# A change to a kernel

A Trainium2 kernel in raw Bass. Each change is traced through the code before it is run; then its result is given, and at the end why.

## The inputs

From the reference program:

~~~python
D_MODEL = 2048
BATCH = 1
SEQ = 256
DEPTH = 1
HEAD_DIM = 64
N_MIX_HEADS = D_MODEL // HEAD_DIM
A_HEADS = 3 * N_MIX_HEADS // 8
B_GROUPS = N_MIX_HEADS // 4
C_HEADS = N_MIX_HEADS - A_HEADS - B_GROUPS
A_WIDTH = A_HEADS * HEAD_DIM
B_WIDTH = B_GROUPS * HEAD_DIM
C_WIDTH = C_HEADS * HEAD_DIM
D_MIX = A_WIDTH + B_WIDTH + C_WIDTH
DILATED_PATTERNS = ((128, 1), (512, 4), (2048, 16))
BLOCK = 128
REL_BUCKETS = 32
REL_MAX_DISTANCE = 2048
CHUNK = 128
W_LORA = 64
A_LORA = 64
G_LORA = 256
C_LORA = W_LORA + A_LORA + G_LORA
C_IN_COLS = 3 * C_WIDTH + C_LORA
RWKV_GN_EPS = 64e-5
MEM_TOKENS = 256
MEM_HEADS = 4
MEM_HEAD_DIM = 128
MEM_INNER = MEM_HEADS * MEM_HEAD_DIM
D_FF = 5632
CONV_WIDTH = 3
IN_COLS = 3 * A_WIDTH + 2 * B_WIDTH + C_IN_COLS
NORM_EPS = 1e-6
NEG_INF = -1e30
DEPTH_2 = 2
GRID_W = 64
CTX_LEN = 256
D_MIX_2 = D_MODEL
D_CONV = D_MIX_2 // 4
D_ATTN = D_MIX_2 // 2
D_POOL = D_MIX_2 // 4
N_HEADS = 8
V_DIM = D_ATTN // N_HEADS
QK_DIM = V_DIM // 2
def setup_inputs(seed=0):
    out = dict(first_inputs(seed))
    for name, value in second_inputs(seed + 1).items():
        if name != "x":
            out[name + "_2"] = value
    return out
def setup_inputs(seed=0):
    import zlib
    import numpy as np
    out = dict(_drawn_inputs(seed))
    spreads = {}
    factors = {'rwkv_a0': 2.91,
     'rwkv_k_k': 38.327,
     'rwkv_ln_bias': 8.0,
     'ffn_conv_b': 6.769,
     'ctx_2': 4.477,
     'c_ctx_2': 2.921,
     'lam_q1_2': 8.0,
     'lam_k1_2': 8.0,
     'lam_q2_2': 64.0,
     'lam_k2_2': 64.0,
     'subln_g_2': 57.28,
     'pool_scale_2': 46.123}
    for name, (base, spread) in spreads.items():
        noise = np.random.default_rng([zlib.crc32(name.encode()), seed]).standard_normal(out[name].shape)
        drawn = base * np.exp(spread * noise) if base else spread * noise
        out[name] = jnp.asarray(drawn.astype(out[name].dtype))
    for name, factor in factors.items():
        out[name] = (out[name] * factor).astype(out[name].dtype)
    return out
~~~

## The kernel

This version passes the check below. Parts that the changes do not touch are left out, as marked.

~~~python
import math
from contextlib import ExitStack
import numpy as np
import concourse.bass as bass
from concourse import mybir
F32 = mybir.dt.float32
F32R = mybir.dt.float32r
ACT = mybir.ActivationFunctionType
ALU = mybir.AluOpType
AX = mybir.AxisListType
P = 128
T = 256
D = 2048
KC = D // P
HEAD = 64
A_TILES, B_TILES, C_TILES = 6, 4, 6
A_HEADS = 12
# ... lines 18 to 21 left out
SLOTS = 4
SLOT = KC * P
DOWN = FT // 4
RMS1_EPS, GN_EPS, RMS2_EPS, LN2_EPS = 1e-6, 64e-5, 1e-5, 1e-5
# ... lines 26 to 31 left out
TILE0, SLAB0 = {}, {}
_t = _s = 0
for _name, _nt, _ns in STAGES:
# ... lines 35 to 41 stand in the diff
    SPLIT0[_name], RHS0[_name] = _n - _first, 4 * _i
    _n += _nt
VECS = [("g", 96), ("gmem", 16), ("ga", 6), ("gsn", 4), ("gso", 4), ("mulo", 3), ("rw", 6 * 16), ("convf", 88 * 4),
# ... lines 45 to 96 left out
def build(nc, d):
    with ExitStack() as ctx:
# ... lines 99 to 104 left out
        class Memory:
# ... lines 106 to 110 left out
            def __getitem__(self, index):
                rows, c = index
# ... lines 113 to 116 left out
        with ExitStack() as first:
            arena = Memory(first, "_f32", F32)
        arena_r = Memory(ctx, "_f32r", F32R)
        bk = [ctx.enter_context(nc.psum_tensor(f"bank{i}", [P, 512], F32)) for i in range(8)]
        class Area:
            def __init__(self, start, size):
                self.start, self.at, self.end = start, start, start + size
            def take(self, n):
                self.at += n
                assert self.at <= self.end, (self.at, self.end)
                return arena[:, self.at - n:self.at]
        def tiles(ap, n=T):
            return ap.rearrange("p (t n) -> p t n", n=n)
# ... lines 130 to 132 left out
        x_all, h_all, y_all = whole.take(2 * KC * T), whole.take(2 * KC * T), whole.take(2 * KC * T)
        Z_AT = whole.at
        z_all = whole.take(48 * T)
        slot = [ring[:, i * SLOT:(i + 1) * SLOT] for i in range(SLOTS)]
        X, H, Y = ([tiles(a[:, s * KC * T:(s + 1) * KC * T]) for s in range(2)] for a in (x_all, h_all, y_all))
# ... lines 138 to 140 left out
        Z = tiles(z_all)
        HI_AT = whole.at
# ... lines 143 to 145 left out
        class Split:
            def __init__(self, full, hi, lo):
                def view(mem, start, streams):
                    a = mem[:, start:start + streams * KC * T]
                    return a.rearrange("p (s t n) -> p t s n", s=streams, n=T)
                (f_at, n), (h_at, _), (l_at, _) = full, hi, lo
                self.full, self.hi, self.lo = view(arena, f_at, n), view(arena_r, h_at, n), view(arena_r, l_at, n)
                self.hi_f = self.hi.bitcast(F32)
        kbase = whole.take(2 * P)
        ident, ones = kbase[:, 0:P], kbase[:, P:2 * P]
        vecs = whole.take(NV)
        def vec(name):
            o, n = VOFF[name]
            return vecs[:, o:o + n]
        MOD = whole.take(96 * 2).rearrange("p (t s) -> p t s", s=2)
# ... lines 161 to 164 left out
        w_in_slot = [sem(f"w_in_slot{i}") for i in range(SLOTS)]
        gemm_done, gemm_free = sem("gemm_done"), sem("gemm_free")
        sq_ready, sum_ready, var_ready, std_ready, stat_ready = (
            sem(n) for n in ("sq_ready", "sum_ready", "var_ready", "std_ready", "stat_ready"))
# ... lines 169 to 173 left out
        def S(name):
            if name not in named:
                named[name] = sem(name)
            return named[name]
        class Chain:
            def __init__(self, eng, semaphore):
                self.eng, self.sem, self.base, self.i, self.per, self.n = eng, semaphore, 0, None, 0, 0
            def __call__(self, ins):
                self.n += 1
                ins.then_inc(self.sem, 1)
                self.eng.wait_ge(self.sem, self.base + self.n if self.i is None else self.i * self.per + (self.base + self.n))
            def loop(self, i, per):
                self.base, self.i, self.per, self.n = self.base + self.n, i, per, 0
            def end(self, times):
                assert self.n == self.per, f"{self.n} steps in the loop's body, {self.per} said"
                self.base, self.i, self.n = self.base + self.per * times, None, 0
# ... lines 190 to 200 left out
        def at(view, i):
            if isinstance(i, int):
                return view[:, i, :]
# ... lines 204 to 217 stand in the diff
        h1 = Area(H0_AT + KC * T, KC * T)
        G = tiles(h1.take(A_HEADS * T))
        g_line = h1.take(384)
        y1 = Area(Y1_AT, KC * T)
        kmix = y1.take(512)
        sgu_w = tiles(y1.take(8 * P), P)
# ... lines 224 to 248 stand in the diff
        lora_g = [rs.take(T), rs.take(T)]
        rinv, omka = rs.take(T), rs.take(1)
# ... lines 251 to 284 left out
        def _(sp):
# ... lines 286 to 298 left out
            for name, nt, ns in STAGES:
# ... lines 300 to 302 left out
                def load(k, at):
                    sp.dma_start(slot[(s0 + k) % SLOTS][:, 0:size],
                                 src[at, :, :].rearrange("a p n -> p (a n)") if not isinstance(at, int) else src[at, :, :]
                                 ).then_inc(w_in_slot[(s0 + k) % SLOTS], 16)
# ... lines 307 to 324 left out
            sp.dma_start(d["out"], x_all[:, 0:KC * T]).then_inc(S("stored"), 16)
            sp.wait_ge(S("stored"), 16)
        @block.gpsimd
        def _(pool):
            def load(dst, src, name):
                pool.dma_start(dst, src).then_inc(S(name), 16)
# ... lines 331 to 338 left out
            pool.dma_start(d["skew"].rearrange("(h p n) -> h p n", p=P, n=384),
                           g_line[0:A_HEADS, :].rearrange("h (a n) -> h a n", a=1).to_broadcast([A_HEADS, P, 384])
# ... lines 341 to 348 stand in the diff
                load(c_rows[:, s, :], d["c_rows"][s:s + 1, :].to_broadcast([P, D]), "c_loaded")
            for n in range(2):
# ... lines 351 to 358 left out
            for layer in range(2):
# ... lines 360 to 362 left out
                pool.dma_start(d["x_save"][:, 0:w], x_all[:, 0:w]).then_inc(S("x_saved"), 16)
                pool.wait_ge(S("x_saved"), 16 * (layer + 1))
                pool.wait_ge(gemm_done, TILE0[f"in2{layer}"] + 24)
# ... lines 366 to 371 left out
        def _(pe):
            mm = nc.tensor.matmul
            sums, all_sums = [0], [0]
            def colsum(buf, n, width, after=None):
                if all_sums[0]:
                    pe.wait_ge(S("sum_read"), all_sums[0])
                all_sums[0] += 1
                if after:
                    pe.wait_ge(gemm_free, TILE0[after] + TILES[after])
                else:
                    sums[0] += 1
                    pe.wait_ge(sq_ready, sums[0])
                for k in range(n):
                    last = mm(bk[7][:, 0:width], ones, buf[:, k], start=(k == 0), stop=(k == n - 1))
                last.then_inc(sum_ready, 1)
# ... lines 387 to 404 left out
            def gemm3(name, first=0, n=None):
# ... lines 406 to 410 left out
                def tile(j, i, opening=False):
                    pe.wait_ge(w_split, i * 4 + (p0 + j + 1))
                    if not (isinstance(i, int) and t0 + 4 * i + j < banks):
                        pe.wait_ge(gemm_free, i * 4 + (t0 + j + 1 - banks))
# ... lines 415 to 422 left out
                    last.then_inc(gemm_done, 1)
# ... lines 424 to 432 left out
            mm(bk[2][0:A_HEADS, 0:384], vec("table")[0:33, :], kmix[0:33, 0:384], start=True, stop=True
               ).then_inc(S("line_mm"), 1)
# ... lines 435 to 484 stand in the diff
                mm(bk[2][:, T:2 * T], upg[:, 0:P], lora[1], start=True, stop=True)
# ... lines 486 to 493 stand in the diff
                    both = zr[:, t].rearrange("p two n -> p (two n)")
                    mm(bk[4 + m][:, 0:T], b_pad[hd][:, t * P:(t + 1) * P], both, start=True, stop=True)
                    mm(bk[4 + m][:, T:2 * T], k_pad[hd][:, t * P:(t + 1) * P], both, start=True, stop=True)
# ... lines 497 to 502 stand in the diff
                def four(bank, lhs, rhs, last_of=False):
                    for m in range(4):
                        last = mm(bk[bank][:, m * P:(m + 1) * P], lhs[:, m, :], rhs[:, m, :], start=True, stop=True)
# ... lines 506 to 511 stand in the diff
                four(2, m_at, m_a)
                four(3, m_a, m_at, True)
# ... lines 514 to 545 left out
                for m in range(4):
                    t, hd, c = m // 2, m % 2, slice(64 * (m % 2), 64 * (m % 2) + 64)
                    mm(bk[4][:, t * P + 64 * hd:t * P + 64 * hd + 64], prod[m][:, 2 * P:3 * P], tok_vz[:, 0, t, c],
# ... lines 549 to 560 stand in the diff
                    t, o = c // 2, 64 * (c % 2)
# ... lines 562 to 569 left out
                for m in range(4):
                    t, c = m // 2, slice(64 * (m % 2), 64 * (m % 2) + 64)
# ... lines 572 to 581 stand in the diff
            gemm3("out1")
            gemm3("kv")
# ... lines 584 to 605 left out
            for n in range(16):
                s = SLAB0["wo"] + n // 4
                pe.wait_ge(w_in_slot[s % SLOTS], 16 * (s // SLOTS + 1))
# ... lines 609 to 706 left out
        def _(act):
# ... lines 708 to 713 left out
            def root(w=T):
                std()
                f(stat[:, 0:w], stat[:, 0:w], ACT.Sqrt).then_inc(std_ready, 1)
            def high(name, t, i=0):
                s, p = SLAB0[name] + t, SPLIT0[name] + t
                act.wait_ge(w_in_slot[s % SLOTS], (i + (s // SLOTS + 1)) * 16)
                for half in (slice(0, SLOT // 2), slice(SLOT // 2, SLOT)):
                    act.copy(w_hi[p % 2][:, half], slot[s % SLOTS][:, half]).then_inc(w_high, 1)
# ... lines 722 to 726 left out
            def evac(name, dst, func=ACT.Copy, width=T, first=0, n=None, squares=None, view=None, ahead=True, then=()):
                n = TILES[name] if n is None else n
                t0 = TILE0[name] + first
                def tile(j, i, split=ahead):
                    act.wait_ge(gemm_done, i * 4 + (t0 + j + 1))
                    if split:
                        high(name, first + j + 2, i)
                    b = bk[(t0 + j) % 2][:, 0:width]
                    if view:
                        b = b.rearrange("p (s n) -> p s n", n=view)
                    last = f(dst(i * 4 + j), b, func)
                    if squares is not None:
                        last = f(at(squares, i * 4 + j), b, ACT.Square)
                    last.then_inc(gemm_free, 1)
                if not ahead:
                    turns(act, n, tile)
                    return
                turns(act, n - 2, tile)
                for m in range(2):
                    j = n - 2 + m
                    if m < len(then):
                        act.wait_ge(gemm_done, t0 + j + 1)
                        high(*then[m])
                    tile(j, 0, False)
            act.wait_ge(loaded, 48)
            f(h_all[:, 0:KC * T], x_all[:, 0:KC * T], ACT.Square).then_inc(sq_ready, 1)
            act.wait_ge(S("lam_mm"), 1)
            f(lam[:, 4:8], bk[3][:, 0:4], ACT.Exp).then_inc(S("lam_exp"), 1)
            high("in1", 0)
# ... lines 756 to 785 stand in the diff
            f(lora_g[1], Z[:, 46, :], ACT.Sigmoid)
            act.copy(lora[1][64:P, :], Z[64:P, 44, :]).then_inc(S("rw_lora"), 1)
            act.wait_ge(S("rwkv_loaded"), 32)
            with act.Fori(0, C_TILES) as i:
                act.wait_ge(S("rw_y"), i + 1)
                act.copy(upg, at(ups, i)).then_inc(S("rw_up"), 1)
# ... lines 792 to 795 left out
                act.copy(gv, bk[3][:, 0:T]).then_inc(S("rw_sig"), 1)
                act.wait_ge(S("rw_kkss"), i + 1)
                f(rinv, bk[4][:, 0:T], ACT.Sqrt).then_inc(S("rw_kkn"), 1)
                act.wait_ge(S("rw_cs"), i + 1)
# ... lines 800 to 808 stand in the diff
                act.wait_ge(S("rw_nv"), i + 1)
# ... lines 810 to 816 stand in the diff
            act.wait_ge(S("mem_loaded"), 16)
# ... lines 818 to 823 stand in the diff
            evac("out1", lambda t: at(Z, t), squares=H[0], then=(("kv", 0), ("kv", 1)))
            evac("kv", lambda t: at(Z, t + 16), then=(("q", 0), ("q", 1)))
            root()
            act.wait_ge(x_ready, 1)
            f(h_all[:, 0:KC * T], x_all[:, 0:KC * T], ACT.Square).then_inc(sq_ready, 1)
# ... lines 829 to 831 left out
            act.wait_ge(gemm_free, TILE0["q"] + 4)
            act.sem_inc(S("c_out"), 1)
            with act.Fori(0, MEM_HEADS) as i:
                act.wait_ge(S("c_out"), i + 1)
                act.copy(c_q, at(Z, i + 24))
                act.copy(c_v, at(Z, i + 20)).then_inc(S("c_stage"), 1)
                act.wait_ge(S("c_vt"), i + 1)
                act.copy(c_vt, bk[3][:, 0:T].rearrange("p (t n) -> p t n", n=P)).then_inc(S("c_vtok"), 1)
                act.wait_ge(S("c_max"), i + 1)
                for t in range(2):
                    last = f(c_p[:, t, :], bk[2][:, t * T:(t + 1) * T], ACT.Exp, scale=P ** -0.5,
                             bias=c_nm[:, t:t + 1], accum_out=c_den[:, t:t + 1])
                last.then_inc(S("c_exp"), 1)
                act.wait_ge(S("c_pt"), i + 1)
                act.copy(c_pt.rearrange("p t n -> p (t n)"), bk[4][:, :]).then_inc(S("c_ptok"), 1)
                act.wait_ge(S("c_o"), i + 1)
                act.copy(at(Y[0], i), bk[5][:, 0:T]).then_inc(S("c_out"), 1)
            for n in range(16):
                act.wait_ge(gemm_done, TILE0["wo"] + n + 1)
# ... lines 851 to 863 left out
            def up(j, i, ahead=True):
# ... lines 865 to 960 left out
        def _(dve):
# ... lines 962 to 964 left out
            def stt(out, in0, scalar, in1, op0=ALU.mult, op1=ALU.mult):
                return v.scalar_tensor_tensor(out, in0, scalar, in1, op0, op1)
            def tt(out, in0, in1, op=ALU.mult):
                return v.tensor_tensor(out, in0, in1, op)
            def ts(out, in0, s1, s2=None, op0=ALU.mult, op1=ALU.add):
                if s2 is None:
                    return v.tensor_scalar(out, in0, s1, None, op0)
                return v.tensor_scalar(out, in0, s1, s2, op0, op1)
            def wait_sum():
                counts["sum"] += 1
                dve.wait_ge(sum_ready, counts["sum"])
            def rstd(n, eps, w=T):
                wait_sum()
                ts(stat[:, 0:w], bk[7][:, 0:w], 1.0 / n, eps).then_inc(var_ready, 1)
                counts["std"] += 1
                dve.wait_ge(std_ready, counts["std"])
                dve.sem_inc(S("sum_read"), 1)
                step(v.reciprocal(stat[:, 0:w], stat[:, 0:w]))
            def spread(ap, times):
                one = ap.rearrange("p (a n) -> p a n", a=1)
                return one.to_broadcast([P, times, ap.shape[1]]) if times > 1 else one
            def normed(dst, src, gain, n):
                for k in range(n):
                    last = stt(dst[:, k, :], src[:, k, :], gain[:, k:k + 1], stat[:, 0:T])
                return last
# ... lines 990 to 995 left out
            def low(name, t, i=0, halves=(0, 1)):
                s, p = SLAB0[name] + t, SPLIT0[name] + t
                for m in halves:
                    half = slice(m * SLOT // 2, (m + 1) * SLOT // 2)
                    dve.wait_ge(w_high, i * 8 + (2 * p + m + 1))
                    last = tt(w_lo[s % SLOTS][:, half], slot[s % SLOTS][:, half], w_hi[p % 2].bitcast(F32)[:, half], ALU.subtract)
                if m:
                    last.then_inc(w_split, 1)
            def lows(name, first, n):
                turns(dve, n, lambda j, i: low(name, first + j, i))
# ... lines 1006 to 1020 left out
            tt(lam[:, 0:4], vec("lamq"), vec("lamk")).then_inc(S("lam_prod"), 1)
            dve.wait_ge(S("lam_prod"), 1)
            dve.wait_ge(S("line_mm"), 1)
            v.tensor_copy(g_line[0:A_HEADS, :], bk[2][0:A_HEADS, 0:384]).then_inc(S("line_ready"), 1)
            dve.wait_ge(S("lam_exp"), 1)
            step(tt(lam[:, 8:10], lam[:, 4:6], lam[:, 6:8], ALU.subtract))
            for layer in range(2):
# ... lines 1028 to 1030 left out
                step(ts(sub, sub, 1.0 - init))
            rstd(D, RMS1_EPS)
# ... lines 1033 to 1088 stand in the diff
                step(ts(tmp[:, 0:1], z[:, 0:1], -1.0))
                step(stt(z, tmp, vec("mulo")[:, n:n + 1], z, op1=ALU.add))
            v.memset(lora[0], 0.0)
# ... lines 1092 to 1098 stand in the diff
            rwv = vec("rw").rearrange("p (g n) -> p g n", n=16)
            dve.sem_inc(S("rw_y"), 1)
            with dve.Fori(0, C_TILES) as i:
                step.loop(i, 26)
                step(v.tensor_copy(gp, at(rwv, i)))
                v.tensor_scalar(omka, gp[:, KA:KA + 1], -1.0, 1.0, ALU.mult, ALU.add).then_inc(S("rw_gp"), 1)
# ... lines 1105 to 1110 left out
                tt(tmp, kn, kn).then_inc(S("rw_kksq"), 1)
# ... lines 1112 to 1120 left out
                stt(bonus, r_, gp[:, RK:RK + 1], k_).then_inc(S("rw_bonus"), 1)
# ... lines 1122 to 1128 left out
                for hd in range(2):
                    rows = slice(64 * hd, 64 * hd + 64)
# ... lines 1131 to 1155 left out
                v.tensor_copy(flat(m_p2), bk[2][:, :]).then_inc(S("inv_dve"), 1)
# ... lines 1157 to 1164 left out
                v.tensor_copy(flat(m_t), bk[5][:, :]).then_inc(S("inv_dve"), 1)
                multiplied(6)
                v.tensor_copy(flat(m_p4t), bk[2][:, :]).then_inc(S("inv_dve"), 1)
# ... lines 1168 to 1171 left out
                v.tensor_copy(flat(m_p4t), bk[2][:, :]).then_inc(S("inv_dve"), 1)
# ... lines 1173 to 1175 left out
                v.tensor_copy(nv_.rearrange("p t n -> p (t n)"), bk[4][:, 0:T]).then_inc(S("rw_nvr"), 1)
                dve.wait_ge(S("rw_tnv"), i + 1)
                v.tensor_copy(w0_.rearrange("p t n -> p (t n)"), bk[2][:, 0:T]).then_inc(S("rw_w0"), 1)
                dve.wait_ge(S("rw_w0"), i + 1)
                for c in range(4):
                    t, rows = c // 2, slice(64 * (c % 2), 64 * (c % 2) + 64)
                    dve.wait_ge(S("ch_u"), i * 4 + (c + 1))
                    tt(u_[rows, t, :], bk[3][rows, t * P:(t + 1) * P], w0_[rows, t, :], ALU.add).then_inc(S("ch_U"), 1)
# ... lines 1184 to 1190 left out
                tt(yy, bk[4][:, 0:T], yy, ALU.add).then_inc(S("gn"), 1)
# ... lines 1192 to 1195 left out
                ts(rinv, bk[3][:, 0:T], 1.0 / HEAD, GN_EPS).then_inc(S("gn_var"), 1)
# ... lines 1197 to 1200 left out
                step(tt(tmp, bk[5][:, 0:T], v_))
                step(tt(yy, yy, tmp, ALU.add))
# ... lines 1203 to 1208 stand in the diff
            step(normed(Y[0][:, 6:10], Y[0][:, 6:10], vec("gso"), 4))
            dve.sem_inc(rhs_made, 4)
            for q in range(4):
                rhs_low("out1", q)
            rstd(D, RMS1_EPS)
            rhs_made_and_split("kv", norm_quarter(H[1], X[1], vec("gmem")))
            lows("out1", 2, 14)
            low("kv", 0)
            low("kv", 1)
# ... lines 1218 to 1223 stand in the diff
            lows("q", 2, 2)
            with dve.Fori(0, MEM_HEADS) as i:
# ... lines 1226 to 1228 left out
                ts(c_nm, c_nm, P ** -0.5).then_inc(S("c_max"), 1)
# ... lines 1230 to 1241 left out
            def modulation(u, c, i, base=0):
# ... lines 1243 to 1247 left out
                v.scalar_tensor_tensor(mod_junk, mod_w[u], 1.0, c_rows[:, c, :], ALU.mult, ALU.mult,
                                       accum_out=macc[:, 2 * u + c:2 * u + c + 1]).then_inc(done, 1)
# ... lines 1250 to 1255 left out
            def up(j, i, ahead=True):
# ... lines 1257 to 1280 left out
            for layer in range(2):
                part = MOD[:, layer * 48 + 16:layer * 48 + 32, :]
# ... lines 1283 to 1294 left out
            for layer in range(2):
# ... lines 1296 to 1416 left out
                dve.sem_inc(sq_ready, 1)
# ... lines 1418 to 1422 left out
                dve.sem_inc(S("sum_read"), 1)
                dve.sem_inc(S("centred"), 1)
# ... lines 1425 to 1431 left out
                if layer == 0:
                    for s in range(2):
                        step(modulate(1, s))
                    dve.sem_inc(rhs_made, 4)
                    dve.sem_inc(h_ready, 1)
            dve.sem_inc(S("result"), 1)
def tiled(w, chunks):
    k, n = w.shape
# ... lines 1440 to 1445 stand in the diff
    conv = [[p, 8 + p, 4 + p, 12 + p] for p in range(4)]
    return [qkv + sum(gates, []) + sum(conv, []), qkv + sum((g + c for g, c in zip(gates, conv)), [])]
def kernel(**a):
# ... lines 1449 to 1469 left out
    up = tiled(a["ffn_w_up"][0], KC)[order]
# ... lines 1471 to 1475 left out
    arrays = {
        "vecs": np.concatenate([vecs[n] for n, _ in VECS], 1),
# ... lines 1478 to 1484 stand in the diff
        "w_out2": np.concatenate([tiled(w, KC) for w in a["w_out_2"]]),
        "ups": np.concatenate([wa, gup], 2).reshape(P, C_TILES * 3 * P),
# ... lines 1487 to 1504 left out
~~~

## The check

Each version is built for the chip and then run in the instruction-level simulator with its race detector on. The run must end, and the outputs must be finite and agree with the reference within bounds. A version can fail by a data race, a semaphore race, a deadlock, NaN or inf, wrong values, a read of memory that it has not written, or a refusal by the build. The simulator fills memory that was never written with NaN and refuses most reads of bytes that still belong to an earlier tile. The race detector takes semaphore waits and drains, with what follows from them, as order. Queue order serves between TensorE's matmuls and transposes, except in the row-tile case below; on another engine it does not order a compute instruction's write after an earlier compute instruction's read, whatever the distance. It also counts as data races, when nothing orders them, two engines on one PSUM bank and 32-partition quadrant, reads included; two matmuls from different row tiles of one tiling mode into one bank and quadrant; and two Pool instructions in which different Q7 cores both read or both write the same 16 partitions, the cores being counted from each operand's start partition. A wait on an engine's compute instruction covers its earlier compute instructions. Most reads of SBUF or PSUM bytes last written under another tensor's name are refused, padding included.

## Change 1, to the kernel above

~~~diff
--- before.py
+++ after.py
@@ -35,7 +35,7 @@
     TILE0[_name], SLAB0[_name] = _t, _s
     _t, _s = _t + _nt, _s + _ns
 TILES = {name: nt for name, nt, _ in STAGES}
-SPLIT = [("in1", 0, 47), ("out1", 0, 16), ("kv", 0, 8), ("q", 0, 4), ("up", 0, 88), ("in20", 4, 20), ("out20", 0, 16),
+SPLIT = [("in1", 0, 23), ("out1", 0, 16), ("kv", 0, 8), ("q", 0, 4), ("up", 0, 88), ("in20", 4, 20), ("out20", 0, 16),
          ("in21", 4, 20), ("out21", 0, 16)]
 SPLIT0, RHS0, _n = {}, {}, 0
 for _i, (_name, _first, _nt) in enumerate(SPLIT):
@@ -204,14 +204,14 @@
             return view[:, bass.ds(i, 1), :].rearrange("p a n -> p (a n)")
         X0_AT, X1_AT, H0_AT, H1_AT, Y0_AT, Y1_AT = (X_AT + i * KC * T for i in range(6))
         Z28_AT = Z_AT + 28 * T
-        RHS = {"in1": Split((H0_AT, 1), (Y0_AT, 1), (H0_AT, 1)), "out1": Split((Y0_AT, 1), (Z28_AT, 1), (Y0_AT, 1)),
+        RHS = {"in1": Split((H0_AT, 1), (Y0_AT, 1), (Z_AT, 1)), "out1": Split((Y0_AT, 1), (Z28_AT, 1), (Y0_AT, 1)),
                "kv": Split((H1_AT, 1), (Y1_AT, 1), (H1_AT, 1)), "q": Split((H0_AT, 1), (Z28_AT, 1), (H0_AT, 1)),
                "up": Split((H0_AT, 1), (Y0_AT, 1), (H0_AT, 1)), "in20": Split((H0_AT, 2), (Y0_AT, 2), (X0_AT, 2)),
                "out20": Split((Y0_AT, 2), (H0_AT, 2), (Y0_AT, 2)), "in21": Split((H0_AT, 2), (Y0_AT, 2), (X0_AT, 2)),
                "out21": Split((Y0_AT, 1), (H0_AT, 1), (Y0_AT, 1))}
         a1 = Area(SCR.start, SCR.end - SCR.start)
         at_q = [a1.take(T) for _ in range(2)]
-        at_s = [a1.take(384), arena[:, X1_AT + KC * T - 384:X1_AT + KC * T]]
+        at_s = [a1.take(384), arena[:, HI_AT:HI_AT + 384]]
         at_pt = [a1.take(384) for _ in range(2)]
         at_v, at_vt = a1.take(T), tiles(a1.take(T), P)
         at_nm, at_den = a1.take(4), a1.take(4)
@@ -224,25 +224,26 @@
         sgu_b = tiles(y1.take(4 * P), P)
         sgu_t = tiles(y1.take(4 * T))
         sgu_g = tiles(y1.take(2 * 512), 512)
-        rx = Area(X1_AT, KC * T - 384)
+        rx = Area(X1_AT, KC * T)
         krw = rx.take(9 * P + T)
         head_ones, mask4 = krw[:, 0:P], krw[:, P:5 * P]
         lo16, up16, off32, off64 = (krw[:, i * P:(i + 1) * P] for i in range(5, 9))
         reset = krw[:, 9 * P:9 * P + T]
         ups = rx.take(C_TILES * 3 * P).rearrange("p (g n) -> p g n", n=3 * P)
-        rh = Area(H0_AT, 2 * KC * T)
-        rz = Area(Z_AT, 18 * T)
+        rh, r0 = Area(H1_AT, KC * T), Area(X0_AT, KC * T)
+        rz = Area(HI_AT, 2 * SLOT)
         ry = Area(Y1_AT + 2048, 2048)
         rs = Area(SCR.start, SCR.end - SCR.start)
-        m_a, m_at, m_p2, m_p2t, m_p4, m_p4t, m_tt, m_t, m_o32, m_o64 = (tiles(rh.take(4 * P), P) for _ in range(10))
-        zr = rh.take(512).rearrange("p (t two n) -> p t two n", t=2, n=P)
-        hat_b, hat_k = rh.take(T), rh.take(T)
-        tok_bk = rh.take(512).rearrange("p (w t n) -> p w t n", w=2, n=P)
-        r_, k_, v_, kn, av, gv = (rh.take(T) for _ in range(6))
+        m_a, m_at, m_p2, m_p2t, m_p4, m_p4t, m_tt, m_t, m_o32, m_o64 = (
+            tiles((rh if n < 8 else r0).take(4 * P), P) for n in range(10))
+        zr = r0.take(512).rearrange("p (t two n) -> p t two n", t=2, n=P)
+        hat_b, hat_k = r0.take(T), r0.take(T)
+        tok_bk = r0.take(512).rearrange("p (w t n) -> p w t n", w=2, n=P)
+        r_, k_, v_, kn, av, gv = (r0.take(T) for _ in range(6))
         prod = [rz.take(512) for _ in range(4)]
         b_pad, k_pad = [rz.take(T) for _ in range(2)], [rz.take(T) for _ in range(2)]
         tok_vz = rz.take(512).rearrange("p (w t n) -> p w t n", w=2, n=P)
-        nv_, w0_, u_ = (tiles(rz.take(T), P) for _ in range(3))
+        nv_, w0_, u_ = (tiles(a, P) for a in (rz.take(T), rz.take(T), arena[:, Y0_AT:Y0_AT + T]))
         sg, cs, e1_, e2_, e3_, tmp, bonus, yy = (ry.take(T) for _ in range(8))
         tz_, state, gp, upg = rs.take(T), rs.take(P), rs.take(16), rs.take(3 * P)
         lora = [rs.take(T), rs.take(T)]
@@ -341,8 +342,9 @@
                            ).then_inc(S("line_stored"), 16)
             pool.wait_ge(S("line_stored"), 16)
             skewed = d["skew"].rearrange("(h x) -> h x", h=A_HEADS)[:, 127:127 + 383 * P]
+            pool.wait_ge(S("rw_y"), C_TILES + 1)
             load(G, skewed.rearrange("h (p n) -> p h n", n=383)[:, :, 0:T], "G_loaded")
-            pool.wait_ge(S("rw_y"), C_TILES + 1)
+            load(x_all[:, 0:KC * T], d["xT"], "x_again")
             load(x_all[:, KC * T:], d["memT"], "mem_loaded")
             pool.wait_ge(gemm_done, TILE0["kv"] + TILES["kv"])
             for s in range(2):
@@ -435,50 +437,24 @@
             pe.wait_ge(S("lam_prod"), 1)
             mm(bk[3][:, 0:4], ones, lam[:, 0:4], start=True, stop=True).then_inc(S("lam_mm"), 1)
             colsum(H[0], KC, T)
-            gemm3("in1")
-            pe.wait_ge(S("a_zero"), 1)
-            with pe.Fori(0, A_TILES) as i:
-                for hd in range(2):
-                    pe.wait_ge(S("a_q"), i * 2 + (hd + 1))
-                    b = bk[2 + hd]
-                    mm(b[:, 0:T], at_q[hd][:, P:T], at(Z, i + A_TILES), start=True, stop=True)
-                    mm(b[:, T:T + P], at_q[hd][:, 0:P], Z[:, bass.ds(i + A_TILES, 1), 0:P].rearrange("p a n -> p (a n)"),
-                       start=True, stop=True).then_inc(S("a_s"), 1)
-                pe.wait_ge(S("a_v"), i + 1)
-                for t in range(2):
-                    last = nc.tensor.transpose(bk[4][:, t * P:(t + 1) * P], at_v[:, t * P:(t + 1) * P], ident)
-                last.then_inc(S("a_vt"), 1)
-                for hd in range(2):
-                    pe.wait_ge(S("a_p"), i * 2 + (hd + 1))
-                    p, b = at_s[hd], bk[5 + hd]
-                    for n, o in enumerate((T, 0, P)):
-                        last = nc.tensor.transpose(b[:, n * P:(n + 1) * P], p[:, o:o + P], ident)
-                    last.then_inc(S("a_pt"), 1)
-                pe.wait_ge(S("a_vtok"), i + 1)
-                pe.wait_ge(S("a_out"), i + 1)
-                for hd in range(2):
-                    pe.wait_ge(S("a_ptok"), i * 2 + (hd + 1))
-                    o = bk[7][64 * hd:64 * hd + 64, :]
-                    mm(o[:, 0:T], at_vt[:, 0, 64 * hd:64 * hd + 64], at_pt[hd][:, 0:T], start=True, stop=False)
-                    last = mm(o[:, P:T], at_vt[:, 1, 64 * hd:64 * hd + 64], at_pt[hd][:, T:T + P], start=False, stop=True)
-                last.then_inc(S("a_o"), 1)
-            colsum(Z[:, 22:26], B_TILES, T)
-            colsum(sgu_t, B_TILES, T)
-            pe.wait_ge(S("g_normed"), 1)
-            for t in range(2):
-                for c in range(B_TILES):
-                    last = nc.tensor.transpose(bk[2 + t][:, c * P:(c + 1) * P], Z[:, 22 + c, t * P:(t + 1) * P], ident)
-            last.then_inc(S("g_turned"), 1)
-            pe.wait_ge(S("g_token"), 1)
-            pe.wait_ge(S("sgu_masked"), 1)
-            for g in range(8):
-                ct, o = g // 2, 64 * (g % 2)
-                for t in range(2):
-                    last = mm(bk[4 + ct // 2][o:o + 64, (ct % 2) * T + t * P:(ct % 2) * T + (t + 1) * P],
-                              sgu_g[:, t, g * 64:(g + 1) * 64], sgu_w[:, g, :], start=True, stop=True)
-            last.then_inc(S("mixed"), 1)
+            gemm3("in1", 0, 23)
+            def projection1(i):
+                for j in range(4):
+                    t = 23 + j
+                    pe.wait_ge(w_in_slot[t % SLOTS], (i + (t // SLOTS + 1)) * 16)
+                    pe.wait_ge(gemm_free, i * 4 + (t - 1))
+                    for k in range(KC):
+                        last = mm(bk[t % 2][:, 0:T], slot[t % SLOTS][:, k * P:(k + 1) * P], H[0][:, k, :],
+                                  start=(k == 0), stop=(k == KC - 1))
+                        if k == KC - 1:
+                            last.then_inc(gemm_done, 1)
+                        yield
             pe.wait_ge(S("rw_lora"), 1)
             with pe.Fori(0, C_TILES) as i:
+                pieces = projection1(i)
+                def beside1(n):
+                    for _ in range(n):
+                        next(pieces)
                 pe.wait_ge(S("rw_up"), i + 1)
                 pe.wait_ge(S("rw_y"), i + 1)
                 mm(bk[2][:, 0:T], upg[:, 0:P], lora[0], start=True, stop=True)
@@ -486,8 +462,10 @@
                 for k in range(2):
                     last = mm(bk[3][:, 0:T], upg[:, (k + 1) * P:(k + 2) * P], lora_g[k], start=(k == 0), stop=(k == 1))
                 last.then_inc(S("rw_upmm"), 1)
+                beside1(8)
                 pe.wait_ge(S("rw_kksq"), i + 1)
                 mm(bk[4][:, 0:T], head_ones, tmp, start=True, stop=True).then_inc(S("rw_kkss"), 1)
+                beside1(26)
                 pe.wait_ge(S("rw_ops"), i + 1)
                 for m in range(4):
                     t, hd = m // 2, m % 2
@@ -497,6 +475,7 @@
                     last = mm(bk[2][:, m * P:(m + 1) * P], zr[:, t, 0, :], b_pad[hd][:, t * P:(t + 1) * P],
                               start=True, stop=True)
                 last.then_inc(S("rw_prod"), 1)
+                beside1(8)
                 pe.wait_ge(S("rw_bonus"), i + 1)
                 pe.wait_ge(S("inv_dve"), i * 10 + 1)
                 step = [0]
@@ -506,6 +485,7 @@
                     if last_of:
                         last.then_inc(S("inv_mm"), 1)
                 def evacuated(dve, act=None):
+                    beside1(1)
                     pe.wait_ge(S("inv_dve"), i * 10 + dve)
                     if act:
                         pe.wait_ge(S("inv_act"), i * 3 + act)
@@ -549,12 +529,14 @@
                        start=True, stop=True)
                     last = mm(bk[5][c, t * P:(t + 1) * P], tok_vz[:, 1, t, c], m_tt[:, m, :], start=True, stop=True)
                 last.then_inc(S("rw_nv"), 1)
+                beside1(2)
                 pe.wait_ge(S("rw_nvr"), i + 1)
                 for m in range(4):
                     t, hd = m // 2, m % 2
                     last = mm(bk[2][:, t * P + 64 * hd:t * P + 64 * hd + 64], m_tt[:, m, :],
                               nv_[:, t, 64 * hd:64 * hd + 64], start=True, stop=True)
                 last.then_inc(S("rw_tnv"), 1)
+                beside1(1)
                 pe.wait_ge(S("rw_w0"), i + 1)
                 pe.wait_ge(S("rw_tz"), i + 1)
                 for c in range(4):
@@ -572,10 +554,54 @@
                     mm(bk[4][c, t * P:(t + 1) * P], u_[:, t, c], prod[m][:, P:2 * P], start=True, stop=False)
                     mm(bk[4][c, t * P:(t + 1) * P], tok_vz[:, 0, t, c], prod[m][:, 3 * P:4 * P], start=False, stop=True)
                 mm(bk[5][:, 0:T], head_ones, bonus, start=True, stop=True).then_inc(S("rw_yi"), 1)
+                beside1(3)
                 pe.wait_ge(S("gn"), i * 2 + 1)
                 mm(bk[2][:, 0:T], head_ones, yy, start=True, stop=True).then_inc(S("gn_sum"), 1)
                 pe.wait_ge(S("gn"), i * 2 + 2)
                 mm(bk[3][:, 0:T], head_ones, tmp, start=True, stop=True).then_inc(S("gn_sum"), 1)
+                beside1(7)
+                assert next(pieces, None) is None
+            colsum(Z[:, 22:26], B_TILES, T)
+            colsum(sgu_t, B_TILES, T)
+            pe.wait_ge(S("g_normed"), 1)
+            for t in range(2):
+                for c in range(B_TILES):
+                    last = nc.tensor.transpose(bk[2 + t][:, c * P:(c + 1) * P], Z[:, 22 + c, t * P:(t + 1) * P], ident)
+            last.then_inc(S("g_turned"), 1)
+            pe.wait_ge(S("g_token"), 1)
+            pe.wait_ge(S("sgu_masked"), 1)
+            for g in range(8):
+                ct, o = g // 2, 64 * (g % 2)
+                for t in range(2):
+                    last = mm(bk[4 + ct // 2][o:o + 64, (ct % 2) * T + t * P:(ct % 2) * T + (t + 1) * P],
+                              sgu_g[:, t, g * 64:(g + 1) * 64], sgu_w[:, g, :], start=True, stop=True)
+            last.then_inc(S("mixed"), 1)
+            pe.wait_ge(S("a_zero"), 1)
+            with pe.Fori(0, A_TILES) as i:
+                for hd in range(2):
+                    pe.wait_ge(S("a_q"), i * 2 + (hd + 1))
+                    b = bk[2 + hd]
+                    mm(b[:, 0:T], at_q[hd][:, P:T], at(Z, i + A_TILES), start=True, stop=True)
+                    mm(b[:, T:T + P], at_q[hd][:, 0:P], Z[:, bass.ds(i + A_TILES, 1), 0:P].rearrange("p a n -> p (a n)"),
+                       start=True, stop=True).then_inc(S("a_s"), 1)
+                pe.wait_ge(S("a_v"), i + 1)
+                for t in range(2):
+                    last = nc.tensor.transpose(bk[4][:, t * P:(t + 1) * P], at_v[:, t * P:(t + 1) * P], ident)
+                last.then_inc(S("a_vt"), 1)
+                for hd in range(2):
+                    pe.wait_ge(S("a_p"), i * 2 + (hd + 1))
+                    p, b = at_s[hd], bk[5 + hd]
+                    for n, o in enumerate((T, 0, P)):
+                        last = nc.tensor.transpose(b[:, n * P:(n + 1) * P], p[:, o:o + P], ident)
+                    last.then_inc(S("a_pt"), 1)
+                pe.wait_ge(S("a_vtok"), i + 1)
+                pe.wait_ge(S("a_out"), i + 1)
+                for hd in range(2):
+                    pe.wait_ge(S("a_ptok"), i * 2 + (hd + 1))
+                    o = bk[7][64 * hd:64 * hd + 64, :]
+                    mm(o[:, 0:T], at_vt[:, 0, 64 * hd:64 * hd + 64], at_pt[hd][:, 0:T], start=True, stop=False)
+                    last = mm(o[:, P:T], at_vt[:, 1, 64 * hd:64 * hd + 64], at_pt[hd][:, T:T + P], start=False, stop=True)
+                last.then_inc(S("a_o"), 1)
             colsum(H[0], A_TILES, T)
             colsum(H[0][:, 6:10], B_TILES, T)
             colsum(Y[1], KC, T)
@@ -756,30 +782,10 @@
             high("in1", 1)
             root()
             rhs_highs("in1")
-            evac("in1", lambda t: at(Z, t), then=(("out1", 0), ("out1", 1)))
-            act.wait_ge(gemm_free, TILE0["in1"] + 47)
-            act.sem_inc(S("a_out"), 1)
-            with act.Fori(0, A_TILES) as i:
-                act.copy(at_v, at(Z, i + 2 * A_TILES)).then_inc(S("a_v"), 1)
-                act.wait_ge(S("a_vt"), i + 1)
-                act.copy(at_vt, bk[4][:, 0:T].rearrange("p (t n) -> p t n", n=P)).then_inc(S("a_vtok"), 1)
-                for hd in range(2):
-                    act.wait_ge(S("a_max"), i * 2 + (hd + 1))
-                    for qt, part in ((0, at_s[hd][:, T:T + P]), (1, at_s[hd][:, 0:T])):
-                        n = 2 * hd + qt
-                        last = f(part, part, ACT.Exp, bias=at_nm[:, n:n + 1], accum_out=at_den[:, n:n + 1])
-                    last.then_inc(S("a_exp"), 1)
-                for hd in range(2):
-                    act.wait_ge(S("a_pt"), i * 2 + (hd + 1))
-                    act.copy(at_pt[hd], bk[5 + hd][:, 0:384]).then_inc(S("a_ptok"), 1)
-                act.wait_ge(S("a_o"), i + 1)
-                act.copy(at(Y[0], i), bk[7][:, 0:T]).then_inc(S("a_out"), 1)
-            f(Z[:, 18:26], Z[:, 18:26], ACT.Gelu_apprx_tanh).then_inc(sq_ready, 1)
-            root()
-            act.wait_ge(S("g_turned"), 1)
-            for t in range(2):
-                last = act.copy(sgu_g[:, t], bk[2 + t][:, :])
-            last.then_inc(S("g_token"), 1)
+            evac("in1", lambda t: at(Z, t + 3) if isinstance(t, int) and t >= 21 else at(Z, t + 26), n=23)
+            def beside1(j, i):
+                act.wait_ge(gemm_done, i * 4 + (23 + j + 1))
+                act.copy(at(Z, i * 4 + j), bk[(23 + j) % 2][:, 0:T]).then_inc(gemm_free, 1)
             act.wait_ge(S("lora_mixed"), 1)
             f(lora[0][0:64, :], Z[0:64, 44, :], ACT.Tanh)
             f(lora_g[0], Z[:, 45, :], ACT.Sigmoid)
@@ -800,9 +806,12 @@
                 f(e1_, cs, ACT.Exp, scale=-DECAY)
                 f(e2_, e2_, ACT.Exp, scale=-DECAY)
                 f(e3_, cs, ACT.Exp, scale=DECAY).then_inc(S("rw_exp"), 1)
+                beside1(0, i)
+                beside1(1, i)
                 for n, (dst, b) in enumerate(((m_p2t, 3), (m_p4t, 3), (m_p2, 2))):
                     act.wait_ge(S("inv_mm"), i * 9 + (n + 1))
                     act.copy(dst.rearrange("p m n -> p (m n)"), bk[b][:, :]).then_inc(S("inv_act"), 1)
+                beside1(2, i)
                 act.wait_ge(S("rw_turned"), i + 1)
                 act.copy(tok_bk.rearrange("p w t n -> p (w t n)"), bk[6][:, :])
                 act.copy(tok_vz.rearrange("p w t n -> p (w t n)"), bk[7][:, :]).then_inc(S("rw_token"), 1)
@@ -810,7 +819,32 @@
                 act.copy(tz_, bk[5][:, 0:T]).then_inc(S("rw_tz"), 1)
                 act.wait_ge(S("gn_var"), i + 1)
                 f(rinv, rinv, ACT.Sqrt).then_inc(S("gn_std"), 1)
-            act.wait_ge(S("rw_y"), C_TILES + 1)
+                beside1(3, i)
+            act.wait_ge(gemm_free, TILE0["in1"] + 47)
+            f(Z[:, 18:26], Z[:, 18:26], ACT.Gelu_apprx_tanh).then_inc(sq_ready, 1)
+            root()
+            act.wait_ge(S("g_turned"), 1)
+            for t in range(2):
+                last = act.copy(sgu_g[:, t], bk[2 + t][:, :])
+            last.then_inc(S("g_token"), 1)
+            act.wait_ge(gemm_free, TILE0["in1"] + 47)
+            act.sem_inc(S("a_out"), 1)
+            with act.Fori(0, A_TILES) as i:
+                act.copy(at_v, at(Z, i + 2 * A_TILES)).then_inc(S("a_v"), 1)
+                act.wait_ge(S("a_vt"), i + 1)
+                act.copy(at_vt, bk[4][:, 0:T].rearrange("p (t n) -> p t n", n=P)).then_inc(S("a_vtok"), 1)
+                for hd in range(2):
+                    act.wait_ge(S("a_max"), i * 2 + (hd + 1))
+                    for qt, part in ((0, at_s[hd][:, T:T + P]), (1, at_s[hd][:, 0:T])):
+                        n = 2 * hd + qt
+                        last = f(part, part, ACT.Exp, bias=at_nm[:, n:n + 1], accum_out=at_den[:, n:n + 1])
+                    last.then_inc(S("a_exp"), 1)
+                for hd in range(2):
+                    act.wait_ge(S("a_pt"), i * 2 + (hd + 1))
+                    act.copy(at_pt[hd], bk[5 + hd][:, 0:384]).then_inc(S("a_ptok"), 1)
+                act.wait_ge(S("a_o"), i + 1)
+                act.copy(at(Y[0], i), bk[7][:, 0:T]).then_inc(S("a_out"), 1)
+            act.wait_ge(S("a_out"), A_TILES + 1)
             act.wait_ge(S("b_gated"), 1)
             f(H[0][:, 0:6], Y[0][:, 0:6], ACT.Square).then_inc(sq_ready, 1)
             f(H[0][:, 6:10], Y[0][:, 6:10], ACT.Square).then_inc(sq_ready, 1)
@@ -818,6 +852,8 @@
             f(y_all[:, KC * T:], x_all[:, KC * T:], ACT.Square).then_inc(sq_ready, 1)
             root()
             root()
+            high("out1", 0)
+            high("out1", 1)
             rhs_highs("out1")
             root()
             rhs_highs("kv")
@@ -1033,56 +1069,12 @@
             low("in1", 0)
             low("in1", 1)
             rhs_made_and_split("in1", norm_quarter(H[0], X[0], gains(0)))
-            for hd in range(2):
-                last = v.memset(at_q[hd], 0.0)
-            last.then_inc(S("a_zero"), 1)
-            dve.wait_ge(S("a_zero"), 1)
             dve.wait_ge(S("mix_loaded"), 16)
             dve.wait_ge(S("sgu_loaded"), 9 * 16)
             step(tt(sgu_w, sgu_w, spread(kmix[:, 384:512], 8)))
             dve.sem_inc(S("sgu_masked"), 1)
-            lows("in1", 2, 45)
-            low("out1", 0)
-            low("out1", 1)
-            dve.wait_ge(S("G_loaded"), 16)
-            dve.wait_ge(gemm_free, TILE0["in1"] + 47)
-            with dve.Fori(0, A_TILES) as i:
-                step.loop(i, 6)
-                dve.wait_ge(S("a_out"), i + 1)
-                for hd in range(2):
-                    rows = slice(64 * hd, 64 * hd + 64)
-                    v.tensor_copy(at_q[hd][rows, :], at(Z, i)[rows, :]).then_inc(S("a_q"), 1)
-                for hd in range(2):
-                    dve.wait_ge(S("a_s"), i * 2 + (hd + 1))
-                    b, g = bk[2 + hd], at(G, i * 2 + hd)
-                    step(stt(at_s[hd][:, 0:T], b[:, 0:T], 0.125, g, op1=ALU.add))
-                    step(stt(at_s[hd][:, T:T + P], b[:, T:T + P], 0.125, g[:, P:T], op1=ALU.add))
-                    v.reduce_max(at_nm[:, 2 * hd + 1:2 * hd + 2], at_s[hd][:, 0:T], AX.X, negate=True)
-                    v.reduce_max(at_nm[:, 2 * hd:2 * hd + 1], at_s[hd][:, T:T + P], AX.X, negate=True
-                                 ).then_inc(S("a_max"), 1)
-                for hd in range(2):
-                    dve.wait_ge(S("a_exp"), i * 2 + (hd + 1))
-                    den = at_den[:, 2 * hd:2 * hd + 2]
-                    step(v.reciprocal(den, den))
-                    ts(at_s[hd][:, 0:T], at_s[hd][:, 0:T], den[:, 1:2])
-                    ts(at_s[hd][:, T:T + P], at_s[hd][:, T:T + P], den[:, 0:1]).then_inc(S("a_p"), 1)
-            step.end(A_TILES)
-            wait_sum()
-            for c in range(B_TILES):
-                last = stt(Z[:, 22 + c, :], bk[7][:, 0:T], -1.0 / 512, Z[:, 22 + c, :], op1=ALU.add)
-            step(last)
-            dve.sem_inc(S("sum_read"), 1)
-            tt(sgu_t, Z[:, 22:26], Z[:, 22:26]).then_inc(sq_ready, 1)
-            rstd(512, RMS1_EPS)
-            normed(Z[:, 22:26], Z[:, 22:26], vec("gsn"), B_TILES).then_inc(S("g_normed"), 1)
-            dve.wait_ge(S("mixed"), 1)
-            for c in range(B_TILES):
-                y = Y[0][:, 6 + c, :]
-                y2 = y.rearrange("p (t n) -> p t n", n=P)
-                m = bk[4 + c // 2][:, (c % 2) * T:(c % 2 + 1) * T].rearrange("p (t n) -> p t n", n=P)
-                step(tt(y2, m, spread(sgu_b[:, c, :], 2), ALU.add))
-                step(tt(y, y, Z[:, 18 + c, :]))
-            dve.sem_inc(S("b_gated"), 1)
+            lows("in1", 2, 21)
+            dve.wait_ge(gemm_free, TILE0["in1"] + 23)
             for n in range(3):
                 z = Z[:, 44 + n, :]
                 tt(tmp[:, 1:T], z[:, 0:T - 1], z[:, 1:T], ALU.subtract)
@@ -1092,7 +1084,7 @@
             step(v.memset(lora[1], 0.0))
             dve.sem_inc(S("lora_mixed"), 1)
             dve.wait_ge(S("rwkv_loaded"), 32)
-            prods = arena[:, Z_AT:Z_AT + 2048].rearrange("p (m n) -> p m n", n=512)
+            prods = arena[:, HI_AT:HI_AT + 2048].rearrange("p (m n) -> p m n", n=512)
             for pad in (*b_pad, *k_pad):
                 last = v.memset(pad, 0.0)
             step(last)
@@ -1203,6 +1195,51 @@
                 tt(at(Y[0], i + 10), yy, gv).then_inc(S("rw_y"), 1)
                 dve.wait_ge(S("rw_y"), i + 2)
             step.end(C_TILES)
+            wait_sum()
+            for c in range(B_TILES):
+                last = stt(Z[:, 22 + c, :], bk[7][:, 0:T], -1.0 / 512, Z[:, 22 + c, :], op1=ALU.add)
+            step(last)
+            dve.sem_inc(S("sum_read"), 1)
+            tt(sgu_t, Z[:, 22:26], Z[:, 22:26]).then_inc(sq_ready, 1)
+            rstd(512, RMS1_EPS)
+            normed(Z[:, 22:26], Z[:, 22:26], vec("gsn"), B_TILES).then_inc(S("g_normed"), 1)
+            dve.wait_ge(S("mixed"), 1)
+            for c in range(B_TILES):
+                y = Y[0][:, 6 + c, :]
+                y2 = y.rearrange("p (t n) -> p t n", n=P)
+                m = bk[4 + c // 2][:, (c % 2) * T:(c % 2 + 1) * T].rearrange("p (t n) -> p t n", n=P)
+                step(tt(y2, m, spread(sgu_b[:, c, :], 2), ALU.add))
+                step(tt(y, y, Z[:, 18 + c, :]))
+            dve.sem_inc(S("b_gated"), 1)
+            for hd in range(2):
+                last = v.memset(at_q[hd], 0.0)
+            last.then_inc(S("a_zero"), 1)
+            dve.wait_ge(S("a_zero"), 1)
+            dve.wait_ge(S("G_loaded"), 16)
+            dve.wait_ge(gemm_free, TILE0["in1"] + 47)
+            with dve.Fori(0, A_TILES) as i:
+                step.loop(i, 6)
+                dve.wait_ge(S("a_out"), i + 1)
+                for hd in range(2):
+                    rows = slice(64 * hd, 64 * hd + 64)
+                    v.tensor_copy(at_q[hd][rows, :], at(Z, i)[rows, :]).then_inc(S("a_q"), 1)
+                for hd in range(2):
+                    dve.wait_ge(S("a_s"), i * 2 + (hd + 1))
+                    b, g = bk[2 + hd], at(G, i * 2 + hd)
+                    step(stt(at_s[hd][:, 0:T], b[:, 0:T], 0.125, g, op1=ALU.add))
+                    step(stt(at_s[hd][:, T:T + P], b[:, T:T + P], 0.125, g[:, P:T], op1=ALU.add))
+                    v.reduce_max(at_nm[:, 2 * hd + 1:2 * hd + 2], at_s[hd][:, 0:T], AX.X, negate=True)
+                    v.reduce_max(at_nm[:, 2 * hd:2 * hd + 1], at_s[hd][:, T:T + P], AX.X, negate=True
+                                 ).then_inc(S("a_max"), 1)
+                for hd in range(2):
+                    dve.wait_ge(S("a_exp"), i * 2 + (hd + 1))
+                    den = at_den[:, 2 * hd:2 * hd + 2]
+                    step(v.reciprocal(den, den))
+                    ts(at_s[hd][:, 0:T], at_s[hd][:, 0:T], den[:, 1:2])
+                    ts(at_s[hd][:, T:T + P], at_s[hd][:, T:T + P], den[:, 0:1]).then_inc(S("a_p"), 1)
+            step.end(A_TILES)
+            low("out1", 0)
+            low("out1", 1)
             rstd(768, RMS1_EPS)
             step(normed(Y[0], Y[0], vec("ga"), 6))
             rstd(512, RMS1_EPS)
@@ -1218,6 +1255,7 @@
             lows("kv", 2, 6)
             low("q", 0)
             low("q", 1)
+            dve.wait_ge(S("x_again"), 16)
             add_norm(Z[:, 0:16], gains(1))
             rstd(D, RMS1_EPS)
             rhs_made_and_split("q", norm_quarter(H[0], X[0], gains(2)))
@@ -1440,6 +1478,8 @@
     return np.ascontiguousarray(w.reshape(chunks, P, n // P, P).transpose(2, 1, 0, 3).reshape(n // P, P, chunks * P))
 def cols(v):
     return v.reshape(-1, P).T
+def in1_order():
+    return list(range(26, 47)) + [24, 25] + list(range(24))
 def in2_order():
     qkv = list(range(16, 40))
     gates = [[40 + 2 * p, 41 + 2 * p, 48 + p, 52 + p] for p in range(4)]
@@ -1478,7 +1518,7 @@
         "xT": act(a["x"][0]), "memT": act(a["mem"][0]), "ctxT": act(a["ctx_2"][0]),
         "w_mod": a["w_mod_2"].transpose(0, 2, 1).reshape(96, P, D),
         "c_rows": np.stack([a["c_2"][0], a["c_ctx_2"]]),
-        "w_in": tiled(a["w_in"][0], KC), "w_out": tiled(a["w_out"][0], KC), "w_kv": tiled(a["mem_wkv"][0], KC),
+        "w_in": tiled(a["w_in"][0], KC)[in1_order()], "w_out": tiled(a["w_out"][0], KC), "w_kv": tiled(a["mem_wkv"][0], KC),
         "w_q": tiled(a["mem_wq"][0], KC), "w_o": o.reshape(4, 4, P, 512).transpose(0, 2, 1, 3).reshape(4, P, 2048),
         "w_up": up, "w_down": down.reshape(16, P, 4, DOWN * P).transpose(0, 2, 1, 3).reshape(64, P, DOWN * P),
         "w_in2": np.concatenate([tiled(w, KC)[o] for w, o in zip(a["w_in_2"], in2_order())]),
~~~

### Trace

1. The diff, hunk by hunk.
- `SPLIT` in1: 47 to 23, which shifts every later `SPLIT0`.
- `RHS["in1"]` lo moves to Z_AT; `at_s[1]` moves to HI_AT.
- rwkv scratch: `rh` covers H1, `r0` covers X0, `rz` covers HI_AT with 2*SLOT, `u_` lies at Y0.
- Pool: the G load moves behind `rw_y`; a new load `x_again` refills X0.
- PE: `gemm3("in1", 0, 23)`, generator `projection1` beside rwkv on banks 0/1; sgu and attention follow.
- ACT: evac of 23 tiles, `beside1` copies, sgu and attention moved, `high("out1", 0/1)` behind two `root()` calls.
- DVE: `lows("in1", 2, 21)`, wait for gemm_free 23, sgu and attention after rwkv, `low("out1", 0/1)` after attention; `prods` moves; `x_again` wait.
- Host: `in1_order`.

2. Do tile numbers agree? `in1_order` gives 21 + 2 + 24 = 47 tiles. Positions 0 to 20 hold 26 to 46, positions 21 and 22 hold 24 and 25, and 23 to 46 hold 0 to 23. The evac maps t < 21 to Z[t+26]. Its tail `tile(j, 0, False)` has int t = 21, 22 and gives Z[24], Z[25]. `beside1(j, i)` writes Z[4i+j], 0 to 23. All 47 are covered once.

3. Does the generator run out exactly? It yields 4 * 16 = 64 times. The fixed calls give 8+26+8+2+1+3+7 = 55. `evacuated` supplies one per call, some of them in left-out lines; nine are needed, matching the nine `inv_mm` steps per trip implied by `i * 9`. The builder's own assert checks this, and the printed lines show no disagreement.

4. Slabs and banks. Trip 0, j=0: t=23, slot 3, wait w_in_slot 96, the sixth fill. Trip 3, j=1: t=24, slot 0, (3+7)*16=160, slab 36, the tenth fill. Trip 5, j=3: t=26, slot 2, (5+7)*16=192, slab 46, the twelfth fill. Bank t%2 waits `gemm_free >= 4i+t-1`: 22 on the first tile, 45 on the last, so the tile two earlier has been copied. The trip is four tiles long, so parity holds. The refill waits in the sync stream are left out.

5. Does the unsplit matmul find its right operand? `H[0]` is the full in1 operand. Its low part now goes to Z tiles 0 to 15 and no longer over H0. Early evacuations touch Z 24 to 46 only. Z[0] is first written by `beside1` after gemm_done 24, and the Trainium skill's TensorE page says matmuls complete in program order, so the readers of the low part are finished.

6. Is scratch over the w_hi buffers safe? `rz` takes 4*512 + 4*256 + 512 + 512 = 4096 = 2*SLOT columns. DVE waits for `gemm_free` 23 before the pad memsets; behind that stand the split matmuls. `u_` at Y0 tile 0 follows the same wait. X0 as scratch is refilled by `x_again` behind `rw_y` 7, and DVE waits for it before `add_norm`. These close.

7. Does moving the G load cover all of H1? G needs 12*256 = 3072 columns and is now loaded after rwkv. `g_line` is H1 columns 3072 to 3456, read by the DMA that counts `line_stored`. `m_tt` is the seventh area in `rh`, columns 3072 to 3584. DVE's `G_loaded` wait formerly stood ahead of rwkv and carried the order after `line_stored`; it now comes after. The printed Pool stream waits `line_stored`, then `rw_y`, signalling nothing between. The writer of `m_tt` lies in left-out lines, as may another wait. This remains a possible race on 12 partitions.

8. Does the moved weight preparation for out1 agree between ACT and DVE? `SPLIT0["out1"]` is 23. `high` increments `w_high` twice per tile: in1 tiles 0 and 1 before the evac, 2 to 22 inside it, total 46. With `then=()` none for out1 comes there. The only calls that can give 47 and more are the new `high("out1", 0)` and those behind it.

9. DVE at that point, in queue order: `step.end(A_TILES)`, `low("out1", 0)`, `low("out1", 1)`, `rstd(768, RMS1_EPS)`. With p=23, m=0, `dve.wait_ge(w_high, i * 8 + (2 * p + m + 1))` asks for 47. The value is 46, so DVE stands until ACT issues `high("out1", 0)`.

10. ACT at that point: the Squares increment `sq_ready`, then `root()`, `root()`, `high("out1", 0)`. Does `root()` need anything from DVE behind its wait? `root` calls `std()`, whose body is left out, but its partner is `rstd`, which increments `var_ready` and then waits `std_ready`. ACT roots before this: in1 (1), sgu (2). DVE increments before this: `rstd(D, ...)` for in1 (1), `rstd(512, ...)` for sgu (2). The third root therefore needs the third `var_ready`, from `rstd(768)`, which stands behind both lows. Taking the root without that wait would read a `stat` not yet made, so the handshake must be there.

11. Can another stream break the cycle? PE performs `colsum(H[0], A_TILES, T)` and increments `sum_ready`, but DVE has not reached `wait_sum`. No PE, Pool or sync line increments `w_high` or `var_ready`. In the version before, the out1 highs were in the in1 evac through `then=(("out1", 0), ("out1", 1))`, ahead of these roots; the move put them behind. DVE waits on `w_high` 47, ACT waits on `var_ready` 3, and each is produced behind the other's wait.

12. The remaining order: `a_out` runs 1 to 7 and ACT waits for 7, its own last increment; `b_gated` is given before attention. PE, ACT and DVE all take sgu before attention, so no cycle arises earlier. Forecast: the cycle in steps 9 and 10 stops every schedule after mixer attention. The race of step 7 would be met earlier, in rwkv's first trip, but rests partly on unseen lines, so it ranks second.

Verdict before the run: it deadlocks (chance of passing: 3 in 100).

### Result

The version failed with a data race.

~~~text
RaceCondition: Single-core race (core 0)
WRITE(h_f32) without proper synchronization with prior op READ(h_f32) that updates line_stored to 16, but this WRITE only waited on line_stored >= 0. The prior op is SDMA packets on SWDGE queue 0 (qPoolDynamic) engines 0,1,2,3,4,5,6,7,8,9,10,11 (#12 on engine 0).
Prior Instruction I-563 :  PL DMACopy wait:S[line_ready]>=1 out=[dt.float32@skew_set:[[384, 1536], [1, 1], [1, 384]]] in=[dt.float32@h_f32_set+7168:[[8192, 12], [0, 128], [1, 384]]] queue=qPoolDynamic mode=Copy oob_is_err=True cce_op=AluOpType.bypass single_packet=False ant_dge_precooked=False  update:S[line_stored]+=16
Current Instruction I-7915 : DVE TensorTensor out=[dt.float32@h_f32_set+7168:[[8192, 128], [1, 512]]] in=[dt.float32@h_f32_set+4608:[[8192, 128], [1, 512]], dt.float32@rest_f32_set:[[4048, 128], [0, 4], [1, 128]]] op=AluOpType.add  update:S[inv_dve]++1
~~~

## Trying a fix

Step 7 found it: I-563 reads g_line on 12 partitions (h_f32 offset 7168), and I-7915 writes m_tt there having waited only line_stored >= 0. DVE needs line_stored 16 before rwkv. The deadlock of steps 9 and 10 stands behind, so the out1 highs go ahead of both roots.

~~~diff
--- before.py
+++ after.py
@@ -851,8 +851,8 @@
             act.wait_ge(S("mem_loaded"), 16)
             f(y_all[:, KC * T:], x_all[:, KC * T:], ACT.Square).then_inc(sq_ready, 1)
+            high("out1", 0)
+            high("out1", 1)
             root()
             root()
-            high("out1", 0)
-            high("out1", 1)
             rhs_highs("out1")
             root()
@@ -1085,4 +1085,5 @@
             dve.sem_inc(S("lora_mixed"), 1)
             dve.wait_ge(S("rwkv_loaded"), 32)
+            dve.wait_ge(S("line_stored"), 16)
             prods = arena[:, HI_AT:HI_AT + 2048].rearrange("p (m n) -> p m n", n=512)
             for pad in (*b_pad, *k_pad):
~~~

The full count of 16 orders m_tt after the DMA's read, and Pool issues that DMA before it waits for rw_y, so no cycle arises. The highs bring w_high to 50 before ACT needs the third var_ready; they still follow a_out 7, so at_s[1] at HI_AT is dead. The risk is in left-out lines: the refill waits of the sync stream and other lifetimes over X0, H1 and the w_hi buffers. Chance of passing: 66 in 100.

The patched version passed the check.

The run confirms that the version with both hunks passes; neither hunk was run alone, and the patched version was not run on a chip. The wait cures the open order at its source, and the moved highs remove the cycle that the trace counted. The wait holds DVE from the pad memsets on, though the overlap begins at `m_tt`. The roots now follow the highs; by the printed lines the two lows could move behind `rstd(512, RMS1_EPS)` instead.

## Why change 1 failed

The rule that decides is the check's: semaphore waits and drains, with what follows from them, count as order. The Trainium skill's DMA page agrees that a DMA's data is known to be done only at the full completion count. Before the change `v_` and `kn` lay over `g_line`, and Pool's G load behind its own wait, with DVE's `G_loaded` wait ahead of rwkv, protected them.

A chip has the same open hazard: a late read would store a corrupted bias line. How likely the overlap is in time was not run.

For the deadlock the rule is that a wait cannot be met by an increment that stands, through another engine's queue, behind that same wait.

The trace in hindsight. Step 12 went wrong in its ranking. Step 7 had the columns, the lost `G_loaded` order and the 12 partitions, yet step 12 put it second because it "rests partly on unseen lines". Those lines could have held another wait, but the printed code pointed strongly to the race: `line_stored` is waited on by Pool alone, the next Pool signal sits behind `rw_y` 7, and `m_tt` is rwkv scratch. Step 12 itself said that the race "would be met earlier", so a later deadlock could not be the first failure.

The counts of steps 8 to 11 hold, but no run reached that deadlock: the first stopped at the race, and the patched version no longer has the cycle. The finding is well supported by the printed lines and unproved by a run; that `root()` waits for `var_ready` is inferred, since the body of `std()` is left out.

To carry over. When a load or its wait moves past a phase, list every earlier DMA whose completion reached another engine only through it, and check the new scratch addresses against that DMA's source. Rank an unordered pair in an earlier phase above a deadlock in a later one.
